# A change to a kernel

A Trainium2 kernel in raw Bass. Each change is traced through the code before it is run; then its result is given, and at the end why.

## The inputs

From the reference program:

~~~python
D_MODEL = 1024
BATCH = 1
SEQ = 512
DEPTH = 2
N_MIXERS = 2
N_A_LAYERS = (DEPTH + N_MIXERS - 1) // N_MIXERS
N_B_LAYERS = DEPTH // N_MIXERS
D_FF = 4 * D_MODEL
RMS_EPS = 1e-6
ROPE_THETA = 10000.0
N_MOD = 6
D_RNN = 1280
LRU_BLOCKS = 5
LRU_BLOCK = D_RNN // LRU_BLOCKS
CONV_WIDTH = 4
LRU_C = 8.0
N_HEADS = 16
HEAD_DIM = D_MODEL // N_HEADS
KV_DIM = HEAD_DIM
IDX_HEADS = 8
IDX_DIM = 64
TOPK_MAX = 256
Q_BLOCK = 128
B_WIDTHS = (N_HEADS * HEAD_DIM, KV_DIM, KV_DIM, IDX_HEADS * IDX_DIM, IDX_DIM, IDX_HEADS)
B_IN = sum(B_WIDTHS)
B_SPLITS = tuple(int(v) for v in np.cumsum(B_WIDTHS)[:-1])
GRID_W = 64
CTX_LEN = 256
NORM_EPS = 1e-6
GDN_HEADS = 8
GDN_DK = 64
GDN_DV = 64
GDN_CONV = 5
GDN_CHUNK = 64
GDN_QK_W = GDN_HEADS * GDN_DK
GDN_V_W = GDN_HEADS * GDN_DV
MLA_HEADS = 8
MLA_NOPE = 64
MLA_ROPE = 32
MLA_V = 64
MLA_Q_LORA = 256
MLA_KV_LORA = 128
NA_HEADS = 8
NA_DIM = 64
NA_WIN_H = 8
NA_WIN_W = 16
NA_W = NA_HEADS * NA_DIM
GQA_HEADS = 8
GQA_KV_HEADS = 2
def setup_inputs(seed=0):
    out = dict(first_inputs(seed))
    for name, value in second_inputs(seed + 1).items():
        if name != "x":
            out[name + "_2"] = value
    return out
def setup_inputs(seed=0):
    import zlib
    import numpy as np
    out = dict(_drawn_inputs(seed))
    spreads = {}
    factors = {'norm_mix_g': 3.137,
     'norm_ffn_g': 3.414,
     'a_conv_b': 3.861,
     'a_gate_r_b': 8.0,
     'a_gate_i_b': 8.0,
     'b_q_norm_g': 8.0,
     'b_k_norm_g': 8.0,
     'b_mod_2': 6.067,
     'g_pre_mix_2': 5.113,
     'g_post_mix_2': 7.026,
     'g_pre_ffn_2': 4.87,
     'g_post_ffn_2': 21.812,
     'gdn_a_log_2': 3.469,
     'gdn_out_norm_2': 8.0,
     'mla_q_norm_2': 8.0,
     'mla_w_q_up_2': 3.057,
     'mla_kv_norm_2': 8.0,
     'na_rpb_2': 64.0,
     'gqa_q_norm_2': 21.572,
     'gqa_k_norm_2': 8.0}
    for name, (base, spread) in spreads.items():
        noise = np.random.default_rng([zlib.crc32(name.encode()), seed]).standard_normal(out[name].shape)
        drawn = base * np.exp(spread * noise) if base else spread * noise
        out[name] = jnp.asarray(drawn.astype(out[name].dtype))
    for name, factor in factors.items():
        out[name] = (out[name] * factor).astype(out[name].dtype)
    return out
~~~

## The kernel

This version passes the check below. Parts that the changes do not touch are left out, as marked.

~~~python
from contextlib import ExitStack
import numpy as np
import concourse.bass as bass
from concourse import mybir
F32 = mybir.dt.float32
F32R = mybir.dt.float32r
ALU = mybir.AluOpType
ACT = mybir.ActivationFunctionType
AXX = mybir.AxisListType.X
S, C, ST = 512, 256, 768
NEG = -1.0e30
GONE = -3.0e38
# ... lines 13 to 80 left out
for _n, _w in (("lvF", 896), ("lvB", 896), ("cosM", 512), ("sinM", 512),
               ("triF", 128), ("triB", 128), ("negF", 128), ("negB", 128),
               ("ident", 128), ("bd64", 128), ("rot64", 128), ("rot32", 128),
               ("causal", 128), ("namask", 64), ("eps", 1), ("ones", 128)):
# ... lines 85 to 87 left out
LATER = CONSTS["ident"][0]
# ... lines 89 to 95 left out
def constants():
    p = np.arange(128)
    c = {"ident": np.eye(128), "ones": np.ones((128, 128)), "eps": np.full((128, 1), 1e-6)}
# ... lines 99 to 178 left out
        self.mm, self.tr = e.matmul, e.transpose
# ... lines 180 to 261 left out
class Modulation:
    count = 0
    def __init__(self, st, jobs, alloc_tiles, d_ada, sems, early=()):
# ... lines 265 to 267 left out
        self.base = Modulation.count - len(early) // 2
        Modulation.count += len(jobs) - len(early) // 2
# ... lines 270 to 289 left out
        _, conds, bias, MOD = self.jobs[j]
# ... lines 291 to 305 left out
def program(nc, d_w, d_ada, d_const, d_rope, d_par, d_cond, d_rpb, d_x, d_ctx, d_out):
    with ExitStack() as es:
        with nc.sbuf_tensor("SB", [128, SBW], F32) as SB:
            pass
        PSB = es.enter_context(nc.psum_tensor("PSB", [128, 8 * 512], F32))
# ... lines 311 to 322 left out
        K = {n: cst[:, o:o + w] for n, (o, w) in CONSTS.items()}
        Pm = {n: parm[:, o:o + w] for n, (o, w) in PARAMS.items()}
        ident, ones = K["ident"], K["ones"]
# ... lines 326 to 343 left out
        banks = [PSB[:, i * 512:(i + 1) * 512] for i in range(8)]
# ... lines 345 to 375 left out
        def rounded_tiles(name, n, w, at=None):
# ... lines 377 to 385 left out
        def stage(name, at=arena0):
# ... lines 387 to 585 left out
        def rx(lo, n):
            return banks[6 if lo else 7][:, 0:n]
        def inv_rms(e, A, r, lo, n, waits, key, count=1024.0):
            for w in waits:
                e.wait_ge(*w)
            e.act(r, r, ACT.Ln, scale=1.0 / count, bias=K["eps"][0:r.shape[0], :]).then_inc(*A.up((key + "_ln", lo)))
            e.wait_ge(*A.now())
            e.act(r, r, ACT.Exp, scale=-0.5).then_inc(*A.up((key, lo)))
        def rounded_act(e, A, hr, t, sh, key):
            e.act(hr, t, ACT.Identity, bias=sh).then_inc(*A.up(key))
        ahead_at = (SBW - 2 * GROUP * 128) // 64 * 64
        AHEAD = [rounded_tiles(f"ahead{j}", 1, GROUP * 128, ahead_at + j * GROUP * 128)[0] for j in range(2)]
        next_weights = {}
        def ahead_act(e, name, j):
            hv = next_weights[name]
            hv.act(e, hv.st.act, j)
        def ahead_pool(e, name, j):
            hv = next_weights[name]
            hv.pool(e, hv.st.pool, j)
        def rglru(mod):
            st = stage("rglru")
            P, A, D, G = st.all
            H, SQ = tiles(8, S), tiles(2, S)
            XB = tiles(10, S + 3)
            later = pos[0]
            XCV, HS, M = tiles(10, S), tiles(10, S), tiles(10, S)
            AA = [x[:, 0:S] for x in XB]
            jobs = mod_jobs(0, [(conds[0], lambda: st.at("cond", 0))])
            fill = modulation(st, [jobs[q] for q in (0, 2, 1, 3)] + jobs[4:],
                              [(SB[:, later + 2048 * i:later + 2048 * (i + 1)], sem(f"ada_early{i}")) for i in range(6)])
            silu = alloc(1024)
            gs = small(8)
            c4, z, z2, s, m_, n4 = (small(10) for _ in range(6))
            hb = small(20)
            ring = (0, 1, 2, 3, 4, 5)
            gates = [(2 * n + d, g) for n in range(5) for d in range(2) for g in ("gr", "gi")]
            rows = range(10)
            def sp(e):
                for f in range(8):
                    e.load(X[f], d_x[f, :, :]).then_inc(x_landed, 16)
                at = fill.start()
                for _ in range(4):
                    fill.sp(e, at)
                panels(e, "a_in", 0, 0, 1)
                for _ in range(4):
                    fill.sp(e, at)
                for mt in rows:
                    panels(e, "a_in", 7, mt)
                    fill.sp(e, at)
                for f in range(8):
                    e.load(XC[f], d_ctx[f, :, :]).then_inc(ctx_landed, 16)
                for f, g in gates:
                    panels(e, g, f // 2 * 2 + 1, f % 2)
                    if g == "gr":
                        fill.sp(e, at)
                for mt in rows:
                    panels(e, "a_in", 7, 10 + mt)
                for mt in range(8):
                    panels(e, "a_out", 9, mt)
            def pe(e):
                e.wait_ge(norms_landed, 16)
# ... lines 647 to 652 stand in the diff
                            t, landed = W.tile("a_in", k, mt)
                            e.wait_ge(*landed)
                            e.wait_ge(*st.at("h", k))
                            ins = e.mm(banks[ring[mt]], t, H[k], k == 0, k == 7)
                            if k == 7:
                                ins.then_inc(*P.up(("mm", mt), *W.done("a_in", k, mt)))
                g = linear(e, st, 4, ring, "a_in", rows[4:], 8, H, LAT, lambda k, lo: [])
                for f, name in gates:
                    for k in range(2):
                        t, landed = W.tile(name, f // 2 * 2 + k, f % 2)
                        e.wait_ge(*landed)
                        if k == 0:
                            e.wait_ge(*st.at("bank", g - 6))
                        e.wait_ge(*st.at("conv", f // 2 * 2 + k))
                        done = [("mm", g)] if k else []
                        e.mm(banks[ring[g % 6]], t, XCV[f // 2 * 2 + k], k == 0, k == 1).then_inc(
                            *P.up(*done, *W.done(name, f // 2 * 2 + k, f % 2)))
                    g += 1
                g = linear(e, st, g, ring, "a_in", range(10, 20), 8, H, LAT, lambda k, lo: [])
                e.wait_ge(const_landed, 16)
                linear(e, st, g, ring, "a_out", range(8), 10, HS, LAT, lambda k, lo: [st.at("gated", k)])
                square_sums_pe(e, P, st, H[0], H[2])
            def condition(e, i):
                e.wait_ge(cond_landed[i], 16)
                if i:
                    e.wait_ge(*st.at("cond", i - 1))
                e.act(silu, conds[i], ACT.Tanh, scale=0.5).then_inc(*A.up())
                e.wait_ge(*A.now())
                e.act(conds[i], conds[i], ACT.Copy, scale=0.5).then_inc(*A.up(("half_cond", i)))
            def act(e):
                e.load(parm, d_par).then_inc(par_landed, 16)
                e.load(cst[:, NORMS:NCONST], d_const[:, NORMS:NCONST]).then_inc(norms_landed, 16)
                e.load(conds[0], d_cond[0].partition_broadcast(128)).then_inc(cond_landed[0], 16)
                condition(e, 0)
                e.tables(LOG_EXP)
                e.wait_ge(x_landed, 128)
                for i in range(1, 3):
                    e.load(conds[i], d_cond[i].partition_broadcast(128)).then_inc(cond_landed[i], 16)
                e.load(cst[:, LATER:NORMS], d_const[:, LATER:NORMS]).then_inc(const_landed, 16)
                for f in range(8):
                    if f >= 2:
                        e.wait_ge(*st.at("square_sum", f - 2))
                    e.act(SQ[f % 2], X[f], ACT.Square).then_inc(*A.up(("square", f)))
                inv_rms(e, A, banks[7], 0, S, [st.at("square_sum", 7)], "rx")
                e.wait_ge(par_landed, 16)
                sh = part(mod, 0)
                for f in range(8):
                    e.wait_ge(*st.at("scaled", f))
                    e.wait_ge(*st.at("mod", 2 * (f // 4)))
                    e.act(H[f], H[f], ACT.Identity, bias=sh[:, f:f + 1]).then_inc(*A.up(("h", f)))
                for i in range(1, 3):
                    condition(e, i)
                e.wait_ge(*st.at("minus_abs"))
                e.act(z, z, ACT.Exp).then_inc(*A.up(("exp_minus_abs",)))
                for mt in rows:
                    e.wait_ge(*st.at("mm", mt))
                    e.act(XB[mt][:, 3:3 + S], banks[ring[mt % 6]], ACT.Copy).then_inc(*A.up(("bank", mt), ("xb", mt)))
                g = 10
                for f in rows:
                    for dst, half in ((AA[f], hb[:, f:f + 1]), (M[f], hb[:, 10 + f:11 + f])):
                        e.wait_ge(*st.at("mm", g))
# ... lines 714 to 758 left out
                    v.stt(H[f], X[f], gs[:, f:f + 1], rx(0, S), ALU.mult, ALU.mult).then_inc(*D.up(("scaled", f)))
                for i in range(1, 3):
                    v.wait_ge(*st.at("half_cond", i))
                    v.stt(conds[i], silu, 1.0, conds[i], ALU.add, ALU.mult).then_inc(*D.up(("cond", i)))
                v.ts(hb[:, 0:10], Pm["rb"], 0.5, None, ALU.mult).then_inc(*D.up())
                v.ts(hb[:, 10:20], Pm["ib"], 0.5, None, ALU.mult).then_inc(*D.up(("half_bias",)))
                softplus(v, D, s, Pm["lam"], -1.0, z, z2, m_, st.at)
                v.wait_ge(*st.at("softplus"))
                v.ts(c4, s, -4.0, None, ALU.mult).then_inc(*D.up())
                v.ts(n4, s, 4.0, None, ALU.mult).then_inc(*D.up(("lam",)))
                for mt in rows:
                    fill.dve(v, at, D)
                    w = lambda j: Pm["convw"][:, j * 10 + mt:j * 10 + mt + 1]
                    v.wait_ge(*st.at("xb", mt))
                    v.wait_ge(*st.at("pad", mt))
                    v.ts(XCV[mt], XB[mt][:, 0:S], w(0), Pm["convb"][:, mt:mt + 1], ALU.mult, ALU.add).then_inc(*D.up())
                    for j in range(1, 4):
                        v.wait_ge(*D.now())
                        v.stt(XCV[mt], XB[mt][:, j:j + S], w(j), XCV[mt], ALU.mult, ALU.add).then_inc(*D.up(("conv", mt)))
                for f in rows:
                    fill.dve(v, at, D)
                    v.wait_ge(*st.at("gate", 2 * f + 1))
                    v.stt(HS[f], M[f], 1.0, XCV[f], ALU.add, ALU.mult).then_inc(*D.up(("gated_x", f)))
                fill.dve_flush(v, at, D)
                for f in rows:
                    v.wait_ge(*st.at("a_square", f))
                    v.wait_ge(*st.at("m_tanh", f))
                    v.stt(M[f], SQ[f % 2], 1.0, M[f], ALU.add, ALU.mult).then_inc(*D.up(("m_product", f)))
                for f in rows:
                    v.wait_ge(*st.at("m_sqrt", f))
                    v.stt(M[f], M[f], 0.5, HS[f], ALU.mult, ALU.mult).then_inc(*D.up())
                    v.wait_ge(*D.now())
                    v.scan(HS[f], AA[f], M[f], 0.0, ALU.mult, ALU.add).then_inc(*D.up(("scan", f)))
                for mt in rows:
                    v.wait_ge(*st.at("gelu_tanh", mt))
                    v.stt(AA[mt], AA[mt], 1.0, XCV[mt], ALU.add, ALU.mult).then_inc(*D.up())
                    v.wait_ge(*D.now())
                    v.stt(HS[mt], AA[mt], 0.5, HS[mt], ALU.mult, ALU.mult).then_inc(*D.up(("gated", mt)))
                gate = part(mod, 2)
                v.wait_ge(*st.at("mod", 5))
                for mt in range(8):
                    g = 40 + mt
                    v.wait_ge(*st.at("mm", g))
                    v.stt(X[mt], banks[ring[g % 6]], gate[:, mt:mt + 1], X[mt], ALU.mult, ALU.add).then_inc(*D.up(("bank", g)))
                    if mt:
                        add_square(v, D, st, H[0], H[1 + (mt - 1) % 2], mt - 1)
            def pool(e):
                for mt in rows:
                    e.memset(XB[mt][:, 0:3], 0.0).then_inc(*G.up(("pad", mt)))
                for f in rows:
                    e.wait_ge(*st.at("a", f))
                    if f >= 2:
                        e.wait_ge(*st.at("m_product", f - 2))
                    e.tt(SQ[f % 2], AA[f], AA[f], ALU.mult).then_inc(*G.up(("a_square", f)))
                for mt in rows:
                    t, u = AA[mt], XCV[mt]
                    e.wait_ge(*st.at("u", mt))
                    e.wait_ge(*st.at("scan", mt))
                    e.tt(t, u, u, ALU.mult).then_inc(*G.up())
                    e.wait_ge(*G.now())
                    e.ts(t, t, 0.044715, 1.0, ALU.mult, ALU.add).then_inc(*G.up())
# ... lines 820 to 830 stand in the diff
                return
            if mt > 1:
                v.wait_ge(*st.at("squares", mt - 1))
            v.tt(acc[:, lo:lo + n], acc[:, lo:lo + n], t[:, lo:lo + n] if lo else t[:, 0:n], ALU.add).then_inc(*D.up(("squares", mt)))
        def norm_halves_dve(v, D, st, xs, n, H, lo, gs, sh, T, u0, wait_gs):
            for f in range(9):
                if f < 8:
                    u = u0 + f
                    if u >= len(T):
                        v.wait_ge(*st.at("h", u - len(T)))
                    v.stt(T[u % len(T)][:, 0:n], xs[f], gs[:, f:f + 1], rx(lo, n), ALU.mult, ALU.mult).then_inc(
                        *D.up(("scaled", u)))
                if f >= 1:
                    u = u0 + f - 1
                    v.wait_ge(*st.at("h_hi", u))
                    hf, _, lr = (a[:, lo:lo + n] for a in H[f - 1])
                    v.stt(lr, T[u % len(T)][:, 0:n], sh[:, f - 1:f], hf, ALU.add, ALU.subtract).then_inc(*D.up(("h", u)))
        def norm_halves_act(e, A, st, n, H, lo, sh, T, u0):
            for f in range(8):
                u = u0 + f
                e.wait_ge(*st.at("scaled", u))
                e.act(H[f][1][:, lo:lo + n], T[u % len(T)][:, 0:n], ACT.Identity, bias=sh[:, f:f + 1]).then_inc(
                    *A.up(("h_hi", u)))
        def ffn1(i, mod):
            st = stage(f"ffn1_{i}")
            P, A, D, G = st.all
            H, HID = pairs(8, S), pairs(8, S)
            WS = AHEAD + rounded_tiles(f"ffn1_weights{i}", 1, GROUP * 128)
            T = banks[4:7]
            R, acc = tiles(2, S), alloc(ST)
            SQ = R
            low_row, high_row = PSB[:, 4 * 512:6 * 512], PSB[:, 6 * 512:8 * 512]
            row = lambda x: ((low_row, high_row, low_row)[x], lambda: st.at("row", x))
            first, second = [row(0)], [row(1), row(2)]
            fill = modulation(st, mod_jobs(1, first) + mod_jobs(2, second, 0, 6) if i == 0 else
                              mod_jobs(2, second, 6) + mod_jobs(3, second))
            hooks1, hooks2 = (0, 2, 4), range(1, 7)
            n1, n2 = f"f1_{i}", f"f2_{i}"
            order = [t for t in W.plan if t and t[0] in (n1, n2)]
            hv = next_weights[f"ffn1_{i}"] = HalvesInPlace(st, order, WS)
            gs = small(8)
            ring = (0, 1, 2, 3)
            quarters = range(4)
            def sp(e):
                panels(e, *order[0])
                after(e, st)
                at = fill.start()
                for _ in range(2):
                    fill.sp(e, at)
                for q in quarters:
                    for mt in range(8):
                        panels(e, n1, 7, 8 * q + mt)
                        if mt in hooks1:
                            fill.sp(e, at)
                    for mt in range(8):
                        panels(e, n2, 8 * q + 7, mt)
                        if mt in hooks2:
                            fill.sp(e, at)
            def pe(e):
                after(e, st)
                ready = lambda x, lo: [st.at("h", x)]
# ... lines 892 to 897 left out
                if i == 1:
                    e.wait_ge(*st.at("ctx_squares", 7))
                    e.mm(rx(S, C), ones, acc[:, S:ST]).then_inc(*P.up(("ctx_sum",)))
# ... lines 901 to 1015 left out
        class Attention:
# ... lines 1017 to 1044 left out
            def pe(self, e, hook=None):
                st, P = self.st, self.st.pe
                u = self.u0
                for i, s, _, t, pair, _ in self.steps():
# ... lines 1049 to 1063 left out
                    if t is not None:
                        nk = self.nkeys(self.items[t][2])
                        e.wait_ge(*st.at("p_scaled", t))
                        for lo in range(0, nk, 512):
# ... lines 1068 to 1070 left out
                            for j in range(0, n, 128):
                                e.tr(self.tbanks[u % 2][:, j:j + 128], self.SB_[t % 4][:, lo + j:lo + j + 128], ident).then_inc(
# ... lines 1073 to 1178 left out
        class HeadNorm:
            def __init__(self, st, chunks, hbanks, count, gain, xs, SQ, RST):
                self.st, self.chunks, self.hbanks, self.count, self.gain, self.xs = st, chunks, hbanks, count, gain, xs
# ... lines 1182 to 1202 left out
            def act(self, e, A, i):
# ... lines 1204 to 1206 left out
                for c, (lo, n) in enumerate(self.chunks(i)):
                    b, _ = self.bank(i, c)
                    e.wait_ge(*st.at("head_sum", i, c))
                    e.act(r[:, lo:lo + n], b[:, 0:n], ACT.Ln, scale=1.0 / self.count, bias=K["eps"]).then_inc(
# ... lines 1211 to 1263 left out
        def dsa(mod):
# ... lines 1265 to 1318 left out
            def pe(e):
# ... lines 1320 to 1334 left out
                for b in range(4):
                    e.tr(banks[6][:, 72 * b:72 * b + 72], LT[0][0:72, col(b)], ident[0:72, 0:72]).then_inc(*P.up(("vw_sum", b)))
# ... lines 1337 to 1498 left out
                for b in range(4):
                    e.wait_ge(*st.at("vw", b))
                    e.ts(VW[b][:, 64:72], VW[b][:, 64:72], 8.0 ** -0.5, None, ALU.mult).then_inc(*G.up(("vw_scaled", b)))
                for s in range(9):
                    if s == 3:
                        rot.pool(e, G, 5, True)
                        e.wait_ge(*st.at("turned", 5))
                        e.cp(KH_R, KK).then_inc(*G.up())
                        e.wait_ge(*G.now())
                        e.tt(KL_R, KK, KH, ALU.subtract).then_inc(*G.up(("key",)))
                    if s >= 5:
                        rot.pool(e, G, s + 1, True)
                    hv.pool(e, G, s + 9)
                def last_queries(i):
                    if i < 4:
                        rot.pool(e, G, 10 + i, True)
                    if i == 9:
                        hv.pool(e, G, 18)
                att.pool(e, last_queries)
                for j in range(19, 23):
                    hv.pool(e, G, j)
            return sp, pe, act, dve, pool
        def pre2_dve(v, D, i, m, gname, s_sc, H, both, gl, gc):
            g = Pm[gname][:, 8 * i:8 * i + 8]
            v.stt(gl, m[s_sc][0], 1.0, g, ALU.add, ALU.mult).then_inc(*D.up())
            v.stt(gc, m[s_sc][1], 1.0, g, ALU.add, ALU.mult).then_inc(*D.up())
            v.wait_ge(*D.now())
            norm_dve(v, D, X, S, H, 0, gl, 0)
            if both:
                norm_dve(v, D, XC, C, H, S, gc, 8)
        def pre2_act(e, A, st, m, s_sh, H, both):
            norm_act(e, A, st, S, H, 0, m[s_sh][0], 0)
            if both:
                norm_act(e, A, st, C, H, S, m[s_sh][1], 8)
        def pre2_ready(st):
            return lambda k, lo: [st.at("h", k if lo == 0 else 8 + k)]
        def squares2_act(e, A, st, mt, c, lo, n, y, acc, SQ):
            u = 2 * mt + c
            if u >= 2 + len(SQ):
                e.wait_ge(*st.at("squares", u - len(SQ)))
            e.act(acc[:, lo:lo + n] if mt == 0 else SQ[u % len(SQ)][:, 0:n], y, ACT.Square).then_inc(*A.up(("sq", u)))
        def squares2_dve(v, D, st, mt, c, lo, n, acc, SQ):
            u = 2 * mt + c
            v.wait_ge(*st.at("sq", u))
            if 0 < mt < 7:
                if mt > 1:
                    v.wait_ge(*st.at("squares", u - 2))
                v.tt(acc[:, lo:lo + n], acc[:, lo:lo + n], SQ[u % len(SQ)][:, 0:n], ALU.add).then_inc(*D.up(("squares", u)))
        class Post:
            def __init__(self, st, i, m, gname, s_gt, Y, acc, SQ, both, more, following=None):
                self.following = following
                self.st, self.i, self.m, self.gname, self.s_gt = st, i, m, gname, s_gt
                self.Y, self.acc, self.SQ, self.more, self.pbanks = Y, acc, SQ, more, banks[4:6]
                self.todo = [(0, S, X, 0), (S, C, XC, 1)][:2 if both else 1]
                self.gg = [small(8) for _ in self.todo]
            def pe(self, e, P):
                st = self.st
                for lo, n, _, w in self.todo:
                    e.wait_ge(*st.at("squares", 12 + w))
                    e.mm(self.pbanks[w][:, 0:n], ones, self.acc[:, lo:lo + n], True, False).then_inc(*P.up(("squares_read", w)))
                for lo, n, _, w in self.todo:
# ... lines 1560 to 1570 stand in the diff
                    inv_rms(e, A, self.pbanks[w][:, 0:n], lo, n, [st.at("post_sum", w)], "post")
                if self.following:
                    for j in range(2):
                        ahead_act(e, self.following, j)
                if self.more:
                    for lo, n, xs, w in self.todo:
                        for f in range(8):
                            e.wait_ge(*st.at("added", w, f))
                            e.act(self.Y[f][:, lo:lo + n], xs[f], ACT.Square).then_inc(*A.up(("post_square", w, f)))
                        inv_rms(e, A, rx(lo, n), lo, n, [st.at("next_sum", w)], "next")
            def dve(self, v, D):
                st, g = self.st, Pm[self.gname][:, 8 * self.i:8 * self.i + 8]
                for lo, n, xs, w in self.todo:
                    gg = self.gg[w]
                    v.tt(gg, self.m[self.s_gt][w], g, ALU.mult).then_inc(*D.up())
                    v.wait_ge(*D.now())
                    v.wait_ge(*st.at("post", lo))
                    for f in range(8):
                        y = self.Y[f][:, lo:lo + n]
                        out = y if f % 2 else banks[f // 2][:, 0:n]
                        v.stt(out, y, gg[:, f:f + 1], self.pbanks[w][:, 0:n], ALU.mult, ALU.mult).then_inc(
                            *D.up(("post_scaled", w, f)))
                        if f % 2 == 0:
                            v.wait_ge(*D.now())
                            v.tt(xs[f], out, xs[f], ALU.add).then_inc(*D.up(("added", w, f)))
            def pool(self, e, G):
                st = self.st
                for lo, n, xs, w in self.todo:
                    for f in (1, 3, 5, 7):
                        e.wait_ge(*st.at("post_scaled", w, f))
                        e.tt(xs[f], xs[f], self.Y[f][:, lo:lo + n], ALU.add).then_inc(*G.up(("added", w, f)))
        def even(m):
            st = stage("even")
            P, A, D, G = st.all
            QKV, GT = tiles(12, ST), tiles(4, ST)
            MIXb = SB[:, pos[0]:pos[0] + 8 * ST]
            H = pairs(8, ST)
            RAW = tiles(4, ST)
            AB = alloc(6 * 32)
            mark = pos[0]
            WS = [rounded_tiles(f"even_weights{j}", 1, GROUP * 128, -(-pos[0] // 64) * 64 + j * GROUP * 128)[0] for j in range(2)]
            pos[0] = -(-pos[0] // 64) * 64 + 2 * GROUP * 128
            cw, gl, gc = small(60), small(8), small(8)
            hv = next_weights["even"] = HalvesInPlace(st, [t for t in W.plan if t and t[0] == "e_in"], WS)
            after_weights, pos[0] = pos[0], x0
            PADS = tiles(2, 776)
            HQ = tiles(3, ST)
            assert pos[0] <= xc0
            WS.append((XCR[:, 0:GROUP * 128].bitcast(F32), XCR[:, 0:GROUP * 128]))
            pos[0] = xc0 + GROUP * 128
            HR = tiles(1, ST)
            assert pos[0] <= x0 + 8 * ST
            pos[0] = after_weights
            HR += tiles(1, ST)
            hn = HeadNorm(st, lambda i: BOTH, banks[6:8], 1.0, lambda i: 0.125 if i < 4 else 1.0, QKV[0:8], HQ, HR)
            ABR = HQ[0][0:32, :]
            ring = (0, 1, 2, 3, 4, 5)
            GG, z, z2, mx, spx, GL, ea = alloc(96), alloc(96), alloc(96), alloc(96), alloc(96), alloc(96), alloc(16)
            PG, PB = z, z2
            assert pos[0] <= kept
            v3 = lambda a: a.rearrange("p (b c) -> p b c", b=6)
            spill_landed = sem("spill_landed")
            mts = list(range(13)) + [20] + list(range(13, 20))
            def sp(e):
                panels(e, "e_in", 0, 0)
                after(e, st)
                e.load(spill, XREG).then_inc(spill_landed, 16)
                e.load(cst[:, 0:LATER], d_const[:, 0:LATER]).then_inc(later_landed, 16)
                for mt in mts:
                    panels(e, "e_in", 7, mt)
                e.wait_ge(*st.at("rows", 1))
                for i in range(2):
                    e.load(gate_rows[i].rearrange("n (r t) -> (n r) t", t=128), ROWS[:, i * 128:(i + 1) * 128]).then_inc(rows_out, 16)
            def pe(e):
                after(e, st)
                ready = lambda x, lo: [st.at("h", x if lo == 0 else 8 + x)]
                g = opening3(e, st, ring, hv, [("e_in", 0), ("e_in", 1)], 8, H, BOTH, ready)
                for mt in mts[2:]:
                    if 4 <= mt < 12:
                        hn.pe(e, P, mt - 4)
                    if mt == 20:
                        gate_inputs_pe(e)
                    else:
                        g = linear3(e, st, g, ring, hv, "e_in", [mt], range(8), H, BOTH, ready)
                    if mt == 14:
# ... lines 1656 to 1666 stand in the diff
                for k in range(8):
                    wh, wl, j, used = hv.take("e_in", k, 20)
                    e.wait_ge(*st.at("lo", j))
                    _, xh, xl = H[k]
                    for c, (lo, n) in enumerate(BOTH):
                        ps = banks[6 + c][0:32, 0:n]
                        e.mm(ps, wh[:, 0:32], xh[:, lo:lo + n], k == 0, False)
                        e.mm(ps, wh[:, 0:32], xl[:, lo:lo + n], False, False)
                        ins = e.mm(ps, wl[:, 0:32], xh[:, lo:lo + n], False, k == 7)
                        done = ([("ab_row", c)] if k == 7 else []) + (used if c else [])
                        if done:
                            ins.then_inc(*P.up(*done))
            def gate_columns_pe(e):
                e.wait_ge(*st.at("ab_read", 1))
                for b in range(6):
                    e.tr(banks[6][:, 32 * b:32 * b + 32], ABR[:, col(b)], ident[0:32, 0:32]).then_inc(*P.up(("ab_sum", b)))
            def gate_sums_pe(e):
                e.wait_ge(later_landed, 16)
                e.wait_ge(*st.at("g"))
                e.wait_ge(*st.at("head_ln", 7, 1))
                by_direction = lambda a, d: a.rearrange("p (c d h) -> p c d h", d=2, h=8)[:, :, d, :]
                for d, tri in enumerate(("triF", "triB")):
                    e.mm(by_direction(banks[7][:, 0:96], d), K[tri], by_direction(GG, d))
                e.mm(banks[7][:, 96:192], ones, GG).then_inc(*P.up(("g_sums",)))
            def act(e):
                after(e, st)
                e.wait_ge(ctx_landed, 128)
                norm_halves_act(e, A, st, S, H, 0, m[0][0], banks[4:6], 0)
                norm_halves_act(e, A, st, C, H, S, m[0][1], banks[4:6], 8)
                e.wait_ge(*st.at("h", 15))
                e.wait_ge(spill_landed, 16)
                for mt in range(20):
                    if mt < 12:
                        pd = PADS[mt % 2]
                        for c, (lo, n) in enumerate(BOTH):
                            g, off = 2 * mt + c, 518 if c else 2
                            e.wait_ge(*st.at("mm", g))
                            if mt >= 2:
                                e.wait_ge(*st.at("silu", 2 * mt - 3))
                            e.wait_ge(*st.at("pad", 7))
                            e.act(pd[:, off:off + n], banks[ring[g % 6]][:, 0:n], ACT.Copy).then_inc(
                                *A.up(("bank", g), ("padded", g)))
                        hv.act(e, A, mt + 3)
                        e.wait_ge(*st.at("taps"))
                        for c, (lo, n) in enumerate(BOTH):
                            g, off = 2 * mt + c, 518 if c else 2
                            e.wait_ge(*st.at("padded", g))
                            e.act(QKV[mt][:, lo:lo + n], pd[:, off - 2:off - 2 + n], ACT.Copy, scale=cw[:, mt:mt + 1]).then_inc(
                                *A.up(("first_tap", g)))
                        if 3 <= mt < 11:
                            e.tables(LOG_EXP)
                            hn.act(e, A, mt - 3)
                    if mt >= 13:
                        hv.act(e, A, mt + 4)
                    for c, (lo, n) in enumerate(BOTH):
                        g = 2 * mt + c
                        ps = banks[ring[g % 6]][:, 0:n]
                        e.wait_ge(*st.at("mm", g))
                        if mt >= 16:
                            e.act(RAW[mt - 16][:, lo:lo + n], ps, ACT.Copy).then_inc(*A.up(("bank", g)))
                        elif mt >= 12:
                            e.act(GT[mt - 12][:, lo:lo + n], ps, ACT.Tanh, scale=0.5).then_inc(*A.up(("gate_tanh", g)))
# ... lines 1729 to 1826 left out
        def mla(QKV, GT, MIXb, RAW, AB, mark, spill_landed):
# ... lines 1828 to 1859 left out
                qh, kh = QK[h // 2 % 2][h % 2]
                for c in range(2):
                    if u + c >= 2:
                        e.wait_ge(*st.at("tbank", u + c - 2))
                for k in range(2):
                    t, landed = W.tile("qup", k, h)
                    e.wait_ge(*landed)
                    for c, (lo, n) in enumerate(BOTH):
                        done = [("transposed", u + c)] if k else []
                        e.mm(tb[(u + c) % 2][0:96, 0:n], t[:, 0:96], QD[k][:, lo:lo + n], k == 0, k == 1).then_inc(
                            *P.up(*done, *(W.done("qup", k, h) if c else [])))
                u += 2
                t, landed = W.tile("kvk", 0, h)
                e.wait_ge(*landed)
                for c, (lo, n) in enumerate(BOTH):
                    e.wait_ge(*st.at("tbank", u + c - 2))
                    e.mm(tb[(u + c) % 2][0:64, 0:n], t[:, 0:64], KVD[:, lo:lo + n]).then_inc(
                        *P.up(("transposed", u + c), *(W.done("kvk", 0, h) if c else [])))
                u += 2
                e.wait_ge(*st.at("tbank", u - 2))
                e.wait_ge(*st.at("q", h, 0))
                e.mm(tb[u % 2][0:96, 0:S], K["rot32"][0:96, 0:96], qh[0:96, 0:S]).then_inc(*P.up(("transposed", u), ("q_turn", h)))
                return u + 1
            def project_act(e, h, u):
                qh, kh = QK[h // 2 % 2][h % 2]
                for dst, rows, key in ((qh, 96, "q"), (kh, 64, "k")):
                    for c, (lo, n) in enumerate(BOTH):
                        e.wait_ge(*st.at("transposed", u))
                        if h >= 4 and key == "q" and c == 0:
                            e.wait_ge(*st.at("score", 12 * (h // 2 - 1) - 1))
                        e.act(dst[0:rows, lo:lo + n], tb[u % 2][0:rows, 0:n], ACT.Copy).then_inc(*A.up(("tbank", u), (key, h, c)))
                        u += 1
                return u + 1
            def project_dve(v, h, u):
                v.wait_ge(*st.at("q_turn", h))
                if h >= 2:
                    v.wait_ge(*st.at("q_turned", h - 2))
                v.tt(RT[h % 2][64:96, :], tb[(u + 4) % 2][64:96, 0:S], K["sinM"][64:96, :], ALU.mult).then_inc(
                    *D.up(("tbank", u + 4), ("q_sin", h)))
                return u + 5
            def project_pool(e, h):
                q = QK[h // 2 % 2][h % 2][0][64:96, 0:S]
                e.wait_ge(*st.at("q_turn", h))
                e.tt(q, q, K["cosM"][64:96, :], ALU.mult).then_inc(*G.up())
                e.wait_ge(*G.now())
                e.wait_ge(*st.at("q_sin", h))
                e.tt(q, q, RT[h % 2][64:96, :], ALU.add).then_inc(*G.up(("q_turned", h)))
            def hooked(project, front):
                def hook(i, u):
                    p, r = divmod(i, 12)
                    front(i)
                    return project(2 * (p + 1) + r // 4 - 1, u) if p < 3 and r in (4, 8) else u
                return hook
            def pe(e):
                after(e, st)
                e.wait_ge(spill_landed, 16)
                for c, (lo, n) in enumerate(BOTH):
                    for j in range(2):
                        e.wait_ge(*st.at("sq", c, j))
                        e.mm(banks[2 * c][:, 0:n], ones, T[j][:, 0:n], j == 0, j == 1).then_inc(*P.up(("q_sum", c)))
                    e.wait_ge(*st.at("sq", c, 2))
# ... lines 1921 to 1926 stand in the diff
                    if b < 4:
                        e.wait_ge(*st.at("rms", (b + 0) // 2, b % 2))
                    e.mm(banks[b], KVD[:, col(b)], t).then_inc(*P.up(("v_sum", b), *(W.done("kvv", 0, 0, 4) if b == 5 else [])))
                for x in range(6):
                    e.wait_ge(*st.at("v", x))
                e.wait_ge(*st.at("k_pe", 3))
                e.wait_ge(*st.at("q_normed", 3))
                u = 0
                for h in range(2):
                    u = project_pe(e, h, u)
                att.pe(e, hooked(lambda h, x: project_pe(e, h, x), lambda i: gdn_front["pe"](e, i)))
            def act(e):
                e.tables(LOG_EXP)
                after(e, st)
                e.wait_ge(spill_landed, 16)
                for c, (lo, n) in enumerate(BOTH):
                    for j, x in enumerate((QD[0], QD[1], KVD)):
                        if c:
                            e.wait_ge(*(st.at("q_sum", 0) if j < 2 else st.at("kv_sum", 0)))
                        e.act(T[j][:, 0:n], x[:, lo:lo + n], ACT.Square).then_inc(*A.up(("sq", c, j)))
                for c, (lo, n) in enumerate(BOTH):
                    for j, (r, count, name) in enumerate(((rq, 256.0, "q_sum"), (rk, 128.0, "kv_sum"))):
                        e.wait_ge(*st.at(name, c))
                        e.act(r[:, lo:lo + n], banks[2 * c + j][:, 0:n], ACT.Ln, scale=1.0 / count, bias=K["eps"]).then_inc(*A.up())
                        e.wait_ge(*A.now())
                        e.act(r[:, lo:lo + n], r[:, lo:lo + n], ACT.Exp, scale=-0.5).then_inc(*A.up(("rms", c, j)))
                for b in range(6):
                    e.wait_ge(*st.at("v_sum", b))
                    e.act(VT[b], banks[b], ACT.Copy).then_inc(*A.up(("v", b)))
                u = 0
                for h in range(2):
                    u = project_act(e, h, u)
                att.act(e, hooked(lambda h, x: project_act(e, h, x), lambda i: gdn_front["act"](e, i)))
            def dve(v):
                v.wait_ge(later_landed, 16)
                after(v, st)
                v.wait_ge(spill_landed, 16)
                v.wait_ge(*st.at("k_turn"))
                v.tt(RT[0][64:96, :], banks[7][64:96, :], K["sinM"][64:96, :], ALU.mult).then_inc(*D.up(("k_sin",)))
                for c, (lo, n) in enumerate(BOTH):
                    v.wait_ge(*st.at("rms", c, 0))
                    for j in range(2):
                        x = QD[j][:, lo:lo + n]
                        v.stt(x, x, Pm["mqn"][:, j:j + 1], rq[:, lo:lo + n], ALU.mult, ALU.mult).then_inc(*D.up(("q_scaled", 2 * c + j)))
                    x = KVD[:, lo:lo + n]
                    v.wait_ge(*st.at("rms", c, 1))
                    v.stt(x, x, Pm["mkn"], rk[:, lo:lo + n], ALU.mult, ALU.mult).then_inc(*D.up(("kv_normed", c)))
                u = 0
                v.wait_ge(*st.at("k_pe", 3))
                for h in range(2):
                    u = project_dve(v, h, u)
                att.dve(v, hooked(lambda h, x: project_dve(v, h, x), lambda i: gdn_front["dve"](v, i)))
            def pool(e):
                e.wait_ge(later_landed, 16)
                after(e, st)
                e.wait_ge(spill_landed, 16)
                k = KPE[64:96, 0:S]
                e.wait_ge(*st.at("k_turn"))
                e.tt(k, k, K["cosM"][64:96, :], ALU.mult).then_inc(*G.up())
                e.wait_ge(*G.now())
                e.wait_ge(*st.at("k_sin"))
# ... lines 1988 to 2011 left out
        def gdn(QKV, qkv0, GT, Ob, at):
# ... lines 2013 to 2172 left out
            def pe(e):
# ... lines 2174 to 2185 left out
                def tokens(n, i):
                    if n < 12:
                        d, c, cl, j0 = chunk(n)
                        free(e, n, "tok", i)
                        for f in range(4):
                            e.tr(bank(n, "tok", i)[:, col(f)], (KT, VT_)[i][f][:, cl], ident).then_inc(*P.up(("tok_T", n, i)))
# ... lines 2192 to 2198 left out
                def out(b):
                    free(e, "out", b)
                    e.wait_ge(*st.at("o_normed", b))
                    for f in range(4):
                        e.tr(bank("out", b)[:, col(f)], O[b][:, col(f)], ident).then_inc(*P.up(("o_T", b)))
# ... lines 2204 to 2223 left out
                for _ in range(40):
                    e.mm(bank(0, "y", 0, 4)[:, 0:128], ident, ident)
                for n in range(12):
# ... lines 2227 to 2232 left out
                    def busy(count, *key):
                        for _ in range(count):
                            e.mm(bank(*key)[:, 0:128], ident, ident)
# ... lines 2236 to 2257 left out
                    def turned(lv):
                        for y in range(2):
                            free(e, n, "t", y, lv)
                            e.wait_ge(*st.at("d", n, 1, lv))
                            for x in range(4):
                                e.tr(bank(n, "t", y, lv)[:, col(x)], DM[g0 + y][:, col(x)], ident).then_inc(*P.up(("dt_T", n, y, lv)))
# ... lines 2264 to 2775 left out
        def odd(m):
# ... lines 2777 to 2946 left out
            def pool(e):
# ... lines 2948 to 2955 left out
                for y in range(2):
                    rows = par(1 - y)
                    e.ts(QP[2 * y + 1][1][rows, :].rearrange("p (x c) -> p x c", c=128),
                         ones[rows, :].unsqueeze(1).broadcast_to([64, 4, 128]), 0.0, None, ALU.mult).then_inc(
# ... lines 2960 to 2975 left out
        def odd_attention(OUT, QP, parts, NKP, NV, GKP, GV, mark):
# ... lines 2977 to 3018 left out
            def pool(e):
                after(e, st)
                for y in range(2):
                    rows = par(1 - y)
                    e.ts(QP[2 * y + 5][1][rows, :].rearrange("p (x c) -> p x c", c=128),
                         ones[rows, :].unsqueeze(1).broadcast_to([64, 4, 128]), 0.0, None, ALU.mult).then_inc(
# ... lines 3025 to 3218 left out
~~~

## The check

Each version is built for the chip and then run in the instruction-level simulator with its race detector on. The run must end, and the outputs must be finite and agree with the reference within bounds. A version can fail by a data race, a semaphore race, a deadlock, NaN or inf, wrong values, a read of memory that it has not written, or a refusal by the build. The simulator fills memory that was never written with NaN and refuses most reads of bytes that still belong to an earlier tile. The race detector takes semaphore waits and drains, with what follows from them, as order. Queue order serves between TensorE's matmuls and transposes, except in the row-tile case below; on another engine it does not order a compute instruction's write after an earlier compute instruction's read, whatever the distance. It also counts as data races, when nothing orders them, two engines on one PSUM bank and 32-partition quadrant, reads included; two matmuls from different row tiles of one tiling mode into one bank and quadrant; and two Pool instructions in which different Q7 cores both read or both write the same 16 partitions, the cores being counted from each operand's start partition. A wait on an engine's compute instruction covers its earlier compute instructions. Most reads of SBUF or PSUM bytes last written under another tensor's name are refused, padding included.

## Change 1, to the kernel above

~~~diff
--- before.py
+++ after.py
@@ -647,6 +647,8 @@
                 for f in range(8):
                     e.wait_ge(*st.at("square", f))
                     e.mm(banks[7], ones, SQ[f % 2], f == 0, f == 7).then_inc(*P.up(("square_sum", f)))
+                for _ in range(20):
+                    e.mm(banks[6][:, 0:128], ones, ones)
                 for half in range(2):
                     for mt in range(4):
                         for k in range(4 * half, 4 * half + 4):
@@ -820,11 +822,15 @@
                     e.wait_ge(*G.now())
                     e.tt(t, t, u, ALU.mult).then_inc(*G.up(("gelu_arg", mt)))
             return sp, pe, act, dve, pool
+        def awake(e, count, at):
+            for _ in range(count):
+                e.mm(at, ident, ident)
         def square_sums_pe(e, P, st, acc, last):
             e.wait_ge(*st.at("squares", 6))
             e.mm(banks[7], ones, acc, True, False).then_inc(*P.up(("squares_read",)))
             e.wait_ge(*st.at("sq", 7))
             e.mm(banks[7], ones, last, False, True).then_inc(*P.up(("rms_sum",)))
+            awake(e, 18, banks[0][:, 0:128])
         def add_square(v, D, st, acc, t, mt, lo=0, n=S):
             v.wait_ge(*st.at("sq", mt))
             if mt == 0:
@@ -1560,11 +1566,13 @@
                     e.wait_ge(*st.at("sq", 14 + w))
                     e.mm(self.pbanks[w][:, 0:n], ones, self.SQ[w][:, 0:n], False, True).then_inc(*P.up(("post_sum", w)))
                 if self.more:
+                    awake(e, 14, banks[6][:, 256:384])
                     for lo, n, xs, w in self.todo:
                         for f in range(8):
                             e.wait_ge(*st.at("post_square", w, f))
                             e.mm(rx(lo, n), ones, self.Y[f][:, lo:lo + n], f == 0, f == 7).then_inc(
                                 *P.up(("next_sum", w)))
+                    awake(e, 14, banks[6][:, 256:384])
             def act(self, e, A):
                 st = self.st
                 for lo, n, _, w in self.todo:
@@ -1656,11 +1664,13 @@
                         gate_columns_pe(e)
                     if mt == 18:
                         gate_sums_pe(e)
+                awake(e, 6, banks[6][:, 0:128])
                 for i, src in enumerate((PG, PB)):
                     e.wait_ge(*st.at("permuted", i))
                     e.wait_ge(*st.at("g_gl"))
                     e.wait_ge(*st.at("g_ft"))
                     e.tr(banks[7][0:96, 192 + 128 * i:320 + 128 * i], src, ident).then_inc(*P.up(("rows_T", i)))
+                awake(e, 9, banks[6][:, 0:128])
             def gate_inputs_pe(e):
                 for c, (lo, n) in enumerate(BOTH):
                     e.wait_ge(*st.at("head_ln", 7, c))
@@ -1921,6 +1931,7 @@
                     e.mm(banks[2 * c + 1][:, 0:n], ones, T[2][:, 0:n]).then_inc(*P.up(("kv_sum", c)))
                 e.mm(banks[7][0:96, :], K["rot32"][0:96, 0:96], KPE[0:96, 0:S]).then_inc(*P.up(("k_turn",)))
                 t, landed = W.tile("kvv", 0, 0, 4)
+                awake(e, 14, banks[6][:, 0:128])
                 e.wait_ge(*landed)
                 for b in range(6):
                     e.wait_ge(*st.at("kv_normed", 0 if b < 4 else 1))
~~~

### Trace

1. The hunks in order.
 - rglru pe: 20 matmuls `ones` x `ones` into `banks[6][:, 0:128]`, after the square sums.
 - A new helper `awake` runs `ident` x `ident` with no wait and no increment. `square_sums_pe` calls it 18 times on bank 0, columns 0:128, after `rms_sum`.
 - `Post.pe`, under `self.more`: 14 matmuls into bank 6, columns 256:384, before the `next_sum` loop, and 14 more after it.
 - even pe: 6 matmuls on bank 6 before the `rows_T` transposes, 9 after them.
 - mla pe: 14 on bank 6 before the `kvv` matmuls.
 No semaphore count, pool or shape changes.

2. rglru, bank 6. Is `ones` loaded? The existing `e.mm(banks[7], ones, SQ[f % 2], ...)` reads it after `e.wait_ge(norms_landed, 16)`, and the new lines follow that wait. The ring is banks 0 to 5 and the sum is in bank 7, so no printed rglru access uses bank 6. `inv_rms(e, A, banks[7], ...)` may overlap the fillers, but it touches a different bank. The modulation's scratch lies in omitted lines and is not guessed at.

3. `square_sums_pe` in rglru. `ident` lies at `LATER`, loaded under `const_landed`, which PE waits for before `a_out`. The last groups are g = 40..47, in banks 4, 5, 0, 1, 2, 3, 4, 5. Bank 0 holds g = 42. Can DVE still be reading it? PE waits `("squares", 6)`. That add is issued at mt = 7, after the `v.stt` for g = 47, so the wait covers the read of g = 42 too. The first printed ffn1 temporaries are `banks[4:7]`, so bank 0 closes for this call. The callers in other stages are omitted; whether a following norm uses bank 0 for temporaries cannot be read here.

4. `Post.pe`, first group. `post_sum` is in banks 4 and 5; DVE writes even-f products to `banks[f // 2]`, banks 0 to 3. Bank 6 is not touched by the printed Post code at this point. Does clearing bits hurt? The Trainium skill's PSUM page says a `first_mm` matmul clears the whole bank's bits on the written quadrants. No bank 6 accumulation is open then: the `next_sum` group begins later with `f == 0`. The first group closes within Post.

5. `Post.pe`, second group. `rx(lo, n)` is `banks[6 if lo else 7][:, 0:n]`. For `todo` entry w = 0, (lo, n) = (0, 512), bank 7. For w = 1, (512, 256), bank 6, columns 0:256. Walk w = 1: PE issues f = 0, 1, ... 7, each incrementing `next_sum`; f = 7 completes the key. Then it issues 14 matmuls into bank 6, columns 256:384, with no wait.

6. What does ScalarE do then? It runs `inv_rms(e, A, rx(lo, n), lo, n, [st.at("next_sum", w)], "next")`. For w = 1 this waits only for the f = 7 matmul, then `e.act(r, r, ACT.Ln, ...)` reads and writes bank 6 columns 0:256 on all 128 partitions, followed by `Exp` on the same bytes. Is any filler ordered before that? They come after the increment ScalarE waits for, and carry none of their own. Is ScalarE ordered before them? `awake` has no wait. So neither direction is ordered.

7. Do disjoint columns save it? No. The PSUM page makes the conflict one of bank and 32-partition quadrant, disjoint columns included, for a TensorE write beside a ScalarE read or write. Columns 256:384 avoid the bytes, not the bank.

8. Can w = 1 occur with `more`? `todo` keeps the XC entry when `both` is set, and the `more` branch handles it through `rx(lo, n)`. The consumer is `norm_halves_dve`, which reads `rx(lo, n)`: with XC it is a context norm that needs such a sum. The construction calls are omitted, but the printed branch is plainly built for two entries. With only w = 0, ScalarE would use bank 7 and this pair would vanish.

9. even, bank 6. `gate_columns_pe` writes it and `gate_sums_pe` waits `g`; the bank's last reader before that is in omitted lines, so it stays open. The 9 trailing matmuls hit bank 6 while the `rows_T` data is in bank 7, so they do not disturb that result.

10. mla, bank 6. Printed sums use banks 0 to 3 and `k_turn` uses bank 7; `kvv` writes banks 0 to 5. ScalarE's work there is on `banks[2 * c + j]`, at most 3, and `VT` copies from banks 0 to 5. No printed conflict with bank 6. `ident` is resident.

11. Ranking. Fillers never wait or signal, so they add no deadlock or semaphore race. Their outputs are not read and no accumulation is open in their banks then, so they give no wrong values in the simulator. The firm fault is step 6: the trailing `awake` in `Post.pe` against ScalarE's `Ln` and `Exp` on bank 6, unordered whenever Post runs with context and `more`. The forecast is a PSUM bank data race; the doubt left is the omitted Post arguments.

Verdict before the run: it fails with a data race (chance of passing: 10 in 100).

### Result

The version failed with a data race.

~~~text
PsumBankConflict: PSUM bank conflict (core 0): Activation READ(PSB) and the earlier PE WRITE(PSB) both use PSUM bank 6, partitions 0-31, and nothing orders them: the earlier instruction is PE instruction #8579 and engine Activation is only synchronized with PE instructions through #8569.
Prior Instruction I-14708 :  PE Matmult out=[dt.float32@PSB_set+3328:[[4096, 128], [1, 128]]] in=[dt.float32@SB_set+3328:[[53000, 128], [1, 128]], dt.float32@SB_set+3328:[[53000, 128], [1, 128]]] start_tensor_calc=True stop_tensor_calc=True tile_size=(128, 128) tile_position=(0, 0) 
Current Instruction I-3576 : ACT Activation wait:S[e_out_pe]>=36 out=[dt.float32@PSB_set+3072:[[4096, 128], [1, 256]]] in=[dt.float32@PSB_set+3072:[[4096, 128], [1, 256]], dt.float32@SB_set+4032:[[53000, 128], [1, 1]], 0.0009765625, 0] func=ActivationFunctionType.Ln  update:S[e_out_act]++1
~~~

## Trying a fix

Steps 5 to 7 found this fault. PSB+3328 is bank 6, column 256, the trailing awake; PSB+3072 is ScalarE's Ln for the context sum. ScalarE is ordered only through PE #8569, short of filler #8579. The fillers need a bank already released by its readers and not used by the norm.

~~~diff
--- before.py
+++ after.py
@@ -1573,5 +1573,5 @@
                             e.mm(rx(lo, n), ones, self.Y[f][:, lo:lo + n], f == 0, f == 7).then_inc(
                                 *P.up(("next_sum", w)))
-                    awake(e, 14, banks[6][:, 256:384])
+                    awake(e, 14, banks[0][:, 0:128])
             def act(self, e, A):
                 st = self.st
~~~

Ln and Exp stay on banks 6 and 7. Each post_square follows its added key, so PE's waits before the fillers cover DVE's last printed use of bank 0. The new risk is a following stage that writes norm temporaries to bank 0 before it waits for a later matmul. The printed ffn1 and even temporaries start at bank 4, so that is unlikely, but the ffn2 and odd openings are left out, and later Posts have not yet been reached. Chance of passing: 77 in 100.

The patched version passed the check.

The run confirms that the check finds no conflict once the trailing fillers use bank 0, in later stages too, though the patched version was not run on a chip. The patch cures the fault: it adds no wait and keeps all 14 fillers, so it gives up no part of the change. That following stages leave bank 0 alone rests partly on left-out lines and on the run that passed. The printed code shows no second place to mend.

## Why change 1 failed

The deciding rule, in the check and on the PSUM page of the Trainium skill, goes by bank and 32-partition quadrant, so disjoint columns do not help. Before the change the f = 7 matmul, which ScalarE's wait covers, was PE's last printed write to the bank in `Post.pe`.

The hazard is real on a chip too. The skill reports a collision error and wrong reads when such streams overlap in time; this kernel was not run on one.

The trace in hindsight. The forecast of a data race was right. Steps 5 and 6 decided it, by following w = 1 to bank 6 and finding no order between the fillers and ScalarE; step 7 closed the column excuse. Step 8 inferred the two-entry case because the construction calls are left out; the message confirms it. Steps 2, 3 and 9 left open the modulation's scratch, the other `square_sums_pe` callers and the last bank 6 reader in `even`, all in omitted lines. The patched version keeps those fillers, so the check finds no fault there. The trace named no second fault, and the run showed none.

To carry over. When unsignalled filler matmuls are put after the matmul whose semaphore releases a reader, check that they share no bank and 32-partition quadrant with what that reader then touches, or that a wait orders the two, because unused columns of the same bank and quadrant still conflict.
